# A change to a kernel

A Trainium2 kernel in Tile for eight cores. Each change is traced through the code before it is run; then its result is given, and at the end why.

## The inputs

From the reference program:

~~~python
D_MODEL = 1024
BATCH = 1
SEQ = 1024
DEPTH = 1
CTX_LEN = 256
GRID_W = 64
D_CONV = 1024
CONV_W = 3
N_HEADS = 8
DK = 64
DV = 128
D_MLSTM = N_HEADS * DV
D_FF = 4 * D_MODEL
CHUNK = 128
N_DIR = 2
N_BRANCH = 2
EPS = 1e-6
STATE_SPLITS = (N_HEADS * DK, D_MLSTM, N_DIR * N_HEADS, N_DIR * N_HEADS)
REST_SPLITS = (N_HEADS * DK, D_MLSTM, D_CONV, D_CONV, D_CONV, N_BRANCH * D_MODEL)
COL_SPLITS = STATE_SPLITS + REST_SPLITS
D_IN = sum(COL_SPLITS)
N_STATE_COLS = sum(STATE_SPLITS)
COL_OFFSETS = tuple(np.cumsum(COL_SPLITS)[:-1].tolist())
STATE_OFFSETS = tuple(np.cumsum(STATE_SPLITS)[:-1].tolist())
F_GATE_OFFSET = N_HEADS * DK + D_MLSTM + N_DIR * N_HEADS
kernel_name = "hybrid_conv_mlstm_prefix_dit"
_drawn_inputs = setup_float32
def setup_float32(seed: int = 0) -> dict:
    key = jax.random.key(0)
    ks = jax.random.split(key, 20)
    def nrm(k, shape, s):
        return jax.random.normal(k, shape, jnp.float32) * s
    b_in = nrm(ks[7], (DEPTH, D_IN), 0.02)
    b_in = b_in.at[:, F_GATE_OFFSET:F_GATE_OFFSET + N_DIR * N_HEADS].add(
        jnp.tile(jnp.linspace(3.0, 6.0, N_HEADS), N_DIR))
    return {
        "x": nrm(ks[0], (BATCH, SEQ, D_MODEL), 1.0),
        "c": nrm(ks[1], (BATCH, D_MODEL), 1.0),
        "ctx": nrm(ks[2], (BATCH, CTX_LEN, D_MODEL), 1.0),
        "c_ctx": nrm(ks[3], (D_MODEL,), 1.0),
        "w_mod": nrm(ks[4], (DEPTH, D_MODEL, 6 * D_MODEL), 0.5 * D_MODEL ** -0.5),
        "b_mod": nrm(ks[5], (DEPTH, 6 * D_MODEL), 0.02),
        "norm1_w": 1.0 + nrm(ks[6], (DEPTH, D_MODEL), 0.02),
        "w_in": nrm(ks[8], (DEPTH, D_MODEL, D_IN), D_MODEL ** -0.5),
        "b_in": b_in,
        "conv_w": nrm(ks[9], (DEPTH, CONV_W, D_CONV), 0.5),
        "mlstm_norm_w": 1.0 + nrm(ks[10], (DEPTH, D_MLSTM), 0.02),
        "w_conv_out": nrm(ks[11], (DEPTH, D_CONV, D_MODEL), D_CONV ** -0.5),
        "w_mlstm_out": nrm(ks[12], (DEPTH, D_MLSTM, D_MODEL), D_MLSTM ** -0.5),
        "w_out": nrm(ks[13], (DEPTH, D_MODEL, D_MODEL), D_MODEL ** -0.5),
        "norm2_w": 1.0 + nrm(ks[14], (DEPTH, D_MODEL), 0.02),
        "w_ff1": nrm(ks[15], (DEPTH, D_MODEL, D_FF), D_MODEL ** -0.5),
        "w_ff2": nrm(ks[16], (DEPTH, D_FF, D_MODEL), D_FF ** -0.5),
        "final_norm_w": 1.0 + nrm(ks[17], (D_MODEL,), 0.02),
    }
def setup_float32(seed=0):
    import zlib
    import numpy as np
    out = dict(_drawn_inputs(seed))
    spreads = {}
    factors = {'ctx': 24.792,
     'c_ctx': 27.344,
     'norm1_w': 6.798,
     'mlstm_norm_w': 64.0,
     'norm2_w': 48.784,
     'final_norm_w': 8.045,
     'w_mlstm_out': 3.082}
    for name, (base, spread) in spreads.items():
        noise = np.random.default_rng([zlib.crc32(name.encode()), seed]).standard_normal(out[name].shape)
        drawn = base * np.exp(spread * noise) if base else spread * noise
        out[name] = __import__('jax').numpy.asarray(drawn.astype(out[name].dtype))
    for name, factor in factors.items():
        out[name] = (out[name] * factor).astype(out[name].dtype)
    return out
def setup_inputs():
    return {k: jnp.asarray(v).astype(jnp.bfloat16) for k, v in setup_float32(0).items()}
~~~

## The kernel

This version passes the check below. Parts that the changes do not touch are left out, as marked.

~~~python
# ... lines 1 to 5 stand in the diff
ACT = mybir.ActivationFunctionType
ALU = mybir.AluOpType
P = 128
T = 1024
D = 1024
KD = 8
# ... lines 12 to 17 stand in the diff
        "conv_w": (None, None, EIGHT),
# ... lines 19 to 22 left out
def kernel(tc, ins, outs):
# ... lines 24 to 28 left out
    pid = nc.partition_id()
# ... lines 30 to 35 stand in the diff
        wp = pool("wp", 5)
        rot = pool("rot", 2)
        sm = pool("sm", 2)
        dram = es.enter_context(tc.tile_pool(name="dram", bufs=1, space=bass.MemoryType.DRAM))
        ps_mm = es.enter_context(tc.psum_pool(name="ps_mm", bufs=4))
        ps_tr = es.enter_context(tc.psum_pool(name="ps_tr", bufs=2))
        ps_sm = es.enter_context(tc.psum_pool(name="ps_sm", bufs=2))
        def mmt(shape, dt=F32, name="mm"):
            return ps_mm.tile(shape, dt, name=name, tag="mm")
        def trt(shape, dt=BF16, name="tr"):
            return ps_tr.tile(shape, dt, name=name, tag="tr")
        def smt(shape, dt=F32, name="sm"):
            return ps_sm.tile(shape, dt, name=name, tag="sm")
# ... lines 49 to 55 left out
        xst = big.tile([P, 10, D], BF16, name="xst", tag="xst")
        def load_x(i):
            src, r = (ctx, i) if i < 2 else (x, i - 2)
# ... lines 59 to 61 left out
        wmrg = big.tile([P, KD, 2, P], BF16, name="wmrg", tag="wmrg")
        wcv = big.tile([P, KD, 3, P], BF16, name="wcv", tag="wcv")
# ... lines 64 to 76 left out
        for s in range(3):
            nc.sync.dma_start(out=wcv[:, :, s, :], in_=w6[:, :, 1 + s, bass.ds(pid * P, P)])
        for s in range(2):
            nc.sync.dma_start(out=wmrg[:, :, s, :], in_=w6[:, :, 4 + s, bass.ds(pid * P, P)])
        def kview(w, half):
            return w.rearrange("(k p) n -> p k n", p=P)[:, :, half * 512:(half + 1) * 512]
        srcs = [kview(ins["w_conv_out"][0], hf) for hf in range(2)]
        srcs += [kview(ins["w_mlstm_out"][0], hf) for hf in range(2)]
# ... lines 85 to 99 stand in the diff
        xo = big.tile([P, D], BF16, name="xo")
# ... lines 101 to 107 stand in the diff
                                pattern=[[-1, P]], channel_multiplier=1)
        identb = cst.tile([P, P], BF16, name="identb")
        nc.gpsimd.tensor_copy(out=identb[:], in_=identf[:])
        onesb = cst.tile([1, P], BF16, name="onesb")
        nc.gpsimd.memset(onesb[:], 1.0)
        bm_row = cst.tile([1, 2, P], BF16, name="bm_row")
        bm_v = b_mod.rearrange("o (s d) -> o s d", d=D)
# ... lines 115 to 124 left out
        bmg = cst.tile([1, 2, P], BF16, name="bmg")
# ... lines 126 to 132 left out
        def rsqrt(dst, ss, n, scale):
            t = sm.tile([P, n], F32, name="rs_t", tag="rs_t")
            nc.gpsimd.tensor_scalar(out=t[:], in0=ss, scalar1=scale, scalar2=EPS, op0=ALU.mult, op1=ALU.add)
            nc.gpsimd.tensor_tensor(out=dst, in0=t[:], in1=halfneg[:, 0:n], op=ALU.pow)
        ps_v = trt([P, 16], BF16, name="ps_v")
        nc.tensor.transpose(ps_v[:], cv[:], identb[0:16, 0:16])
        ct = cst.tile([P, 16], F32, name="ct")
# ... lines 140 to 144 left out
        st = cst.tile([P, 2, KD], BF16, name="st")
# ... lines 146 to 156 left out
        xT = big.tile([P, KD, 1280], BF16, name="xT", tag="xT")
        ss = cst.tile([P, 10], F32, name="ss")
        rstd = cst.tile([P, 10], F32, name="rstd")
        def tok_T(i):
            tp = trt([P, KD, P], BF16, name="tp")
            for k in range(KD):
                nc.tensor.transpose(tp[:, k], xst[:, i, k * P:(k + 1) * P], identb[:])
            if i % 3 == 2:
                nc.scalar.copy(out=xT[:, :, i * P:(i + 1) * P], in_=tp[:])
            else:
# ... lines 167 to 175 stand in the diff
        nc.vector.tensor_copy(out=vt[:], in_=ps_w[:])
        nc.vector.tensor_copy(out=wr0[:, :, 256:260],
                              in_=wg[:].rearrange("p k (g h) -> p k g h", h=8)[:, :, :, bass.ds(pid, 1)].rearrange("p k g h -> p k (g h)"))
        nc.vector.tensor_copy(out=br[:, 256:260],
                              in_=bg[:].rearrange("p (g h) -> p g h", h=8)[:, :, bass.ds(pid, 1)].rearrange("p g h -> p (g h)"))
        nc.vector.tensor_scalar(out=wr0[:, :, 64:128], in0=wr0[:, :, 64:128], scalar1=0.125, scalar2=None, op0=ALU.mult)
        nc.vector.tensor_scalar(out=br[:, 64:128], in0=br[:, 64:128], scalar1=0.125, scalar2=None, op0=ALU.mult)
# ... lines 183 to 187 left out
        scl = cst.tile([P, 2, KD], F32, name="scl")
# ... lines 189 to 191 left out
        shb = cst.tile([P, 2, KD, 2], BF16, name="shb")
# ... lines 193 to 196 left out
        for a, dst, go, lo in ((1, wc, 192, 64), (0, wx, 256, 0)):
# ... lines 198 to 204 left out
        for a, lo, hi in ((1, 64, 260), (0, 0, 388)):
            pc = mmt([P, 388], name="pcb")
# ... lines 207 to 221 left out
        def proj_in(i):
# ... lines 223 to 242 left out
        def qk_T(g):
            nc.gpsimd.tensor_copy(out=zsb[:, 2 + 4 * g:6 + 4 * g, 0, 128:192], in_=zsb[:, 2 + 4 * g:6 + 4 * g, 0, 0:64])
            tq = trt([P, 2, 4, P], BF16, name="tq")
            for n in range(4):
                nc.tensor.transpose(tq[:, 0, n], zsb[:, 2 + 4 * g + n, 0, 0:128], identb[:])
            for n in range(4):
                nc.tensor.transpose(tq[:, 1, n], zsb[:, 2 + 4 * g + n, 0, 64:192], identb[:])
# ... lines 250 to 269 stand in the diff
        antif = cst.tile([P, P], F32, name="antif")
# ... lines 271 to 275 left out
        hsel = cst.tile([1, 2, P], F32, name="hsel")
# ... lines 277 to 290 stand in the diff
        nc.gpsimd.memset(MR[:], 0.0)
        MP = cst.tile([1, 2, 2, 12], F32, name="MP")
# ... lines 293 to 302 stand in the diff
                nc.tensor.matmul(pcc[:, s:s + 1], lhsT=wcv[:, k, s, :], rhs=shb[:, 0, k, 0:1], start=(k == 0), stop=(k == 7))
# ... lines 304 to 311 stand in the diff
        for lo, hi, cbt, off in ((0, 2, cbc, 192), (2, 10, cbx, 256)):
            nc.vector.tensor_add(out=G[:].rearrange("p g d i -> p (g d) i")[:, :, lo:hi], in0=gs[:].rearrange("p i g -> p g i")[:, :, lo:hi],
                                 in1=cbt[:, off:off + 4].unsqueeze(2).to_broadcast([P, 4, hi - lo]))
# ... lines 315 to 319 left out
        nc.scalar.activation(ef[:], af[:], ACT.Exp, scale=-1.0)
        lf1 = cst.tile([P, 64], F32, name="lf1")
# ... lines 322 to 387 stand in the diff
        nc.tensor.matmul(ps_g[:, 1], lhsT=ig, rhs=antif[:], start=True, stop=True)
        nc.tensor.matmul(ps_g[:, 2], lhsT=lf[:], rhs=identf[:], start=True, stop=True)
# ... lines 390 to 395 left out
        cm = cst.tile([64, P], F32, name="cm")
# ... lines 397 to 408 stand in the diff
        nc.vector.tensor_copy(out=crow[:, :, 1, 0:2], in_=pcr[:, :, 1, 0:2][:, :, ::-1])
        nc.vector.tensor_copy(out=crow[:, :, 1, 2:10], in_=pcr[:, :, 1, 2:10][:, :, ::-1])
        for d in range(2):
            nc.vector.tensor_tensor_scan(out=MP[:, 0, d, 1:11], data0=crow[:, 0, d], data1=crow[:, 1, d],
                                         initial=0.0, op0=ALU.max, op1=ALU.add)
        nc.vector.tensor_sub(out=MP[:, 1, :, 0:10], in0=MP[:, 0, :, 1:11], in1=crow[:, 1])
        nc.vector.tensor_copy(out=MR[:, :, 0, 0:10], in_=MP[:, :, 0, 0:10])
        nc.vector.tensor_copy(out=MR[:, :, 1, 0:2], in_=MP[:, :, 1, 0:2][:, :, ::-1])
# ... lines 417 to 423 stand in the diff
        for d in range(2):
            nc.tensor.matmul(ps_b[:, 128:138], lhsT=hsel[:, d], rhs=dif[:, d], start=(d == 0), stop=(d == 1))
        nc.vector.tensor_scalar(out=abm[:, 2], in0=cm[:], scalar1=ps_b[0:64, 138:139], scalar2=None, op0=ALU.max)
        abt = cst.tile([64, 3, P], F32, name="abt")
        nc.vector.tensor_copy(out=abt[0:32], in_=abm[0:32])
        nc.vector.tensor_copy(out=abt[32:64], in_=abm[32:64, :, ::-1])
# ... lines 430 to 440 stand in the diff
        Ev = E[:, 0:60].rearrange("p (q d j) -> p q d j", q=3, d=2)
        nc.vector.tensor_sub(out=Ev[:, 0], in0=cols[:, 0, :, 0:10], in1=mbv[:, 1, :, 0:10])
        nc.vector.tensor_sub(out=Ev[:, 1], in0=mbv[:, 0, :, 0:10], in1=cols[:, 2, :, 0:10])
        nc.vector.scalar_tensor_tensor(out=Ev[:, 2], in0=cols[:, 1, :, 0:10], scalar=-1.0, in1=cols[:, 2, :, 0:10], op0=ALU.mult, op1=ALU.subtract)
        nc.vector.tensor_scalar(out=Ev[:, 2], in0=Ev[:, 2], scalar1=88.0, scalar2=None, op0=ALU.min)
        nc.vector.tensor_copy(out=E[:, 60:70], in_=mb[:, 128:138])
# ... lines 447 to 466 stand in the diff
            for q in range(n):
                nc.tensor.matmul(ps_u[:, q], lhsT=kw[:, i0 + q].rearrange("p d k -> p (d k)"), rhs=zsb[:, i0 + q, 1, 0:129], start=True, stop=True)
# ... lines 469 to 482 stand in the diff
        nc.gpsimd.tensor_scalar(out=wnh[:], in0=vt[:, 19:20], scalar1=0.5, scalar2=None, op0=ALU.mult)
        tqs = trt([P, 8, P], BF16, name="tqs")
        for cc in range(8):
            nc.tensor.transpose(tqs[:, cc], qs[:, cc].rearrange("p d k -> p (d k)"), identb[:])
        qsT = big.tile([P, 8, P], BF16, name="qsT")
        nc.vector.tensor_copy(out=qsT[:], in_=tqs[:])
        Dt = big.tile([P, 8, 2, P], BF16, name="Dt", tag="wmod1")
        def dmat(cp):
            ps_d = mmt([P, 2, 2, P], name="ps_d")
            for n in range(2):
                cc = cp * 2 + n
                for d in range(2):
# ... lines 495 to 501 stand in the diff
            for n in range(4):
                nc.tensor.matmul(ps_s[:, n], lhsT=kqT[:, 4 * g + n, :], rhs=qT[:, 4 * g + n, :], start=True, stop=True)
            return ps_s
        hA = big.tile([P, 8, P], F32, name="hA", tag="rB")
# ... lines 506 to 508 left out
        def hout(cc):
            i = cc + 2
            ps_n = mmt([P, 2, 129], name="ps_n")
            nc.tensor.matmul(ps_n[:].rearrange("p d v -> p (d v)"), lhsT=qsT[:, cc], rhs=Cb[:, cc].rearrange("p d v -> p (d v)"),
                             start=True, stop=False)
            for d in range(2):
                nc.tensor.matmul(ps_n[:, d], lhsT=Dt[:, cc, d], rhs=zsb[:, i, 1, 0:129], start=False, stop=(d == 1))
            dn = sm.tile([P, 2], F32, name="dn", tag="dn")
# ... lines 517 to 522 stand in the diff
            hj = sm.tile([P, P], BF16, name="hj", tag="hj")
            nc.scalar.activation(hj[:], hA[:, cc], ACT.Square, accum_out=hss[:, cc:cc + 1])
        def hfin(g):
            sl = slice(4 * g, 4 * g + 4)
            rsqrt(hr[:, sl], hss[:, sl], 4, 1.0 / P)
            ty = trt([P, 4, P], BF16, name="ty")
            for n in range(4):
                cc = 4 * g + n
                nc.vector.scalar_tensor_tensor(out=y[:, cc], in0=hA[:, cc], scalar=hr[:, cc:cc + 1], in1=to1[:, cc, :], op0=ALU.mult, op1=ALU.mult)
# ... lines 532 to 573 stand in the diff
                for k in range(KD):
# ... lines 575 to 613 stand in the diff
        nc.vector.tensor_copy(out=mod2[:], in_=ps_2[:])
# ... lines 615 to 630 stand in the diff
            for f in range(4):
                for k in range(KD):
                    nc.tensor.matmul(pf[:, f], lhsT=wts[6 + nb][:, k, f * P:(f + 1) * P], rhs=h2T[:, k, :], start=(k == 0), stop=(k == 7))
            stream()
            rl = rot.tile([P, 512], F32, name="rl", tag="junk", bufs=1)
            pff = pf[:].rearrange("p f t -> p (f t)")
# ... lines 637 to 657 stand in the diff
~~~

## The check

Each version is built for the chip and then run in the instruction-level simulator with its race detector on. The run must end, and the outputs must be finite and agree with the reference within bounds. A version can fail by a data race, a semaphore race, a deadlock, NaN or inf, wrong values, a read of memory that it has not written, or a refusal by the build. The simulator fills memory that was never written with NaN and refuses most reads of bytes that still belong to an earlier tile. Tile gives a tile its slot at its first write; tiles of one tag take their slots in the order in which the code first writes them, while other ready work may be reordered; a deadlock over slots is found when the kernel is built. The race detector takes semaphore waits and drains, with what follows from them, as order. Queue order serves between TensorE's matmuls and transposes, except in the row-tile case below; on another engine it does not order a compute instruction's write after an earlier compute instruction's read, whatever the distance. It also counts as data races, when nothing orders them, two engines on one PSUM bank and 32-partition quadrant, reads included; two matmuls from different row tiles of one tiling mode into one bank and quadrant; and two Pool instructions in which different Q7 cores both read or both write the same 16 partitions, the cores being counted from each operand's start partition. A wait on an engine's compute instruction covers its earlier compute instructions. Most reads of SBUF or PSUM bytes last written under another tensor's name are refused, padding included.

## Change 1, to the kernel above

~~~diff
--- before.py
+++ after.py
@@ -1,5 +1,6 @@
 from contextlib import ExitStack
 from concourse import bass, mybir
+from concourse.libnrt import PhysicalAddress, get_dma_mask_from_physical, logical_to_physical_core_id
 from concourse.kernels.custom_comms.mesh import tile_mesh_allgather_device, tile_mesh_alltoall_device
 F32 = mybir.dt.float32
 BF16 = mybir.dt.bfloat16
@@ -12,6 +13,7 @@
 EPS = 1e-6
 BIG = -1.0e30
 GROUPS = [list(range(8))]
+NSLOT = 9
 EIGHT = ("core_a", "core_b", "hbm")
 def input_shard_spec():
     return {
@@ -30,6 +32,8 @@
     with ExitStack() as es:
         es.enter_context(nc.allow_non_contiguous_dma("sliced weights"))
         es.enter_context(nc.allow_low_precision("bf16 operands"))
+        ET = mybir.EngineType
+        es.enter_context(tc.manual_schedule(engines={ET.PE, ET.DVE, ET.Activation, ET.Pool, ET.SP}))
         pool = lambda name, bufs=1: es.enter_context(tc.sbuf_pool(name=name, bufs=bufs))
         cst = pool("cst")
         big = pool("big")
@@ -85,15 +89,15 @@
         srcs += [kview(ins["w_out"][0], hf) for hf in range(2)]
         srcs += [ins["w_ff1"][0].rearrange("(k p) n -> p k n", p=P)[:, :, nb * 512:(nb + 1) * 512] for nb in range(8)]
         srcs += [ins["w_ff2"][0][kq * 1024:(kq + 1) * 1024, hf * 512:(hf + 1) * 512].rearrange("(k p) n -> p k n", p=P)
-                 for kq in range(4) for hf in range(2)]
+                 for hf in range(2) for kq in range(4)]
         wts = []
-        def stream(n=1, at=None):
+        slots = [wp.tile([P, KD, 512], BF16, name=f"ws{i}", tag=f"ws{i}", bufs=1)[:] for i in range(5)]
+        def stream(n=1):
             for _ in range(n):
                 if len(wts) < len(srcs):
-                    t = wp.tile([P, KD, 512], BF16, name="wt", tag="wt") if at is None else at.pop(0)
-                    nc.sync.dma_start(out=t[:] if at is None else t, in_=srcs[len(wts)])
-                    wts.append(t if at is None else t)
-        stream(3)
+                    t = slots[len(wts) % NSLOT]
+                    nc.sync.dma_start(out=t, in_=srcs[len(wts)])
+                    wts.append(t)
         wmod2 = big.tile([P, KD, 4, P], BF16, name="wmod2", tag="wmod2")
         for s in range(4):
             nc.sync.dma_start(out=wmod2[:, :, s, :], in_=wm_v[:, :, 2 + s, bass.ds(pid * P, P)])
@@ -101,7 +105,7 @@
         nc.sync.dma_start(out=xo[:], in_=x[bass.ds(pid * P, P), :])
         fw = cst.tile([P, D], BF16, name="fw")
         nc.sync.dma_start(out=fw[:], in_=ins["final_norm_w"][:].rearrange("(o d) -> o d", o=1).to_broadcast([P, D]))
-        stream(2)
+        stream(5)
         identf = cst.tile([P, P], F32, name="identf")
         nc.gpsimd.memset(identf[:], 0.0)
         nc.gpsimd.affine_select(out=identf[:], in_=identf[:], compare_op=ALU.not_equal, fill=1.0, base=0,
@@ -167,9 +171,9 @@
                 nc.vector.tensor_copy(out=xT[:, :, i * P:(i + 1) * P], in_=tp[:])
             junk = rot.tile([P, D], BF16, name="junk", tag="junk", bufs=1)
             nc.scalar.activation(junk[:], xst[:, i, :], ACT.Square, accum_out=ss[:, i:i + 1])
-        for i in range(4):
+        for i in range(2):
             tok_T(i)
-        rsqrt(rstd[:, 0:4], ss[:, 0:4], 4, 1.0 / D)
+        rsqrt(rstd[:, 0:2], ss[:, 0:2], 2, 1.0 / D)
         ps_w = trt([P, 23], BF16, name="ps_w")
         nc.tensor.transpose(ps_w[:], vec[:], identb[0:23, 0:23])
         vt = cst.tile([P, 23], F32, name="vt")
@@ -250,20 +254,17 @@
             nc.vector.tensor_copy(out=qT[0:64, 4 * g:4 * g + 4, :], in_=tq[0:64, 0])
             nc.scalar.copy(out=kqT[:, 4 * g:4 * g + 4, :], in_=tq[:, 1])
         proj_in(0)
+        tok_T(2)
+        proj_in(1)
+        tok_T(3)
+        rsqrt(rstd[:, 2:4], ss[:, 2:4], 2, 1.0 / D)
+        proj_in(2)
         tok_T(4)
-        proj_in(1)
+        proj_in(3)
         tok_T(5)
-        proj_in(2)
+        rsqrt(rstd[:, 4:6], ss[:, 4:6], 2, 1.0 / D)
+        proj_in(4)
         tok_T(6)
-        proj_in(3)
-        tok_T(7)
-        rsqrt(rstd[:, 4:8], ss[:, 4:8], 4, 1.0 / D)
-        proj_in(4)
-        tok_T(8)
-        proj_in(5)
-        tok_T(9)
-        rsqrt(rstd[:, 8:10], ss[:, 8:10], 2, 1.0 / D)
-        proj_in(6)
         nc.gpsimd.dma_start(out=bmg[:], in_=bi_v[:, 4:6, bass.ds(pid * P, P)])
         bm2_row = cst.tile([1, 4, P], BF16, name="bm2_row")
         nc.gpsimd.dma_start(out=bm2_row[:], in_=bm_v[:, 2:6, bass.ds(pid * P, P)])
@@ -277,14 +278,16 @@
         nc.gpsimd.memset(hsel[:], 0.0)
         nc.gpsimd.memset(hsel[:, 0, 0:64], 1.0)
         nc.gpsimd.memset(hsel[:, 1, 64:128], 1.0)
-        negib = cst.tile([64, 64], BF16, name="negib")
-        nc.gpsimd.tensor_scalar(out=negib[:], in0=identf[0:64, 0:64], scalar1=-1.0, scalar2=None, op0=ALU.mult)
+        negib = cst.tile([P, 64], BF16, name="negib")
+        nc.gpsimd.tensor_scalar(out=negib[:], in0=identf[:, 0:64], scalar1=-1.0, scalar2=None, op0=ALU.mult)
         mask = cst.tile([P, 2, P], BF16, name="mask")
         nc.gpsimd.memset(mask[:], 0.0)
         nc.gpsimd.affine_select(out=mask[:, 0], in_=mask[:, 0], compare_op=ALU.is_ge, fill=BIG, base=0,
                                 pattern=[[1, P]], channel_multiplier=-1)
         nc.gpsimd.affine_select(out=mask[:, 1], in_=mask[:, 1], compare_op=ALU.is_ge, fill=BIG, base=0,
                                 pattern=[[-1, P]], channel_multiplier=1)
+        Mb = cst.tile([P, 3, P], BF16, name="Mb")
+        nc.gpsimd.memset(Mb[:], 0.0)
         G = cst.tile([P, 2, 2, 32], F32, name="G")
         nc.gpsimd.memset(G[:], 0.0)
         MR = cst.tile([1, 2, 2, 32], F32, name="MR")
@@ -293,10 +296,19 @@
         nc.gpsimd.memset(MP[:], 0.0)
         Cb = big.tile([P, 8, 2, 129], BF16, name="Cb")
         nc.gpsimd.memset(Cb[:], 0.0)
+        proj_in(5)
+        tok_T(7)
+        rsqrt(rstd[:, 6:8], ss[:, 6:8], 2, 1.0 / D)
+        qk_T(0)
+        proj_in(6)
+        tok_T(8)
         proj_in(7)
-        qk_T(0)
+        tok_T(9)
+        rsqrt(rstd[:, 8:10], ss[:, 8:10], 2, 1.0 / D)
+        wl1 = big.tile([P, 2, KD, 640], BF16, name="wl1", tag="xst")
+        slots += [wl1[:, 0, :, 0:512], wl1[:, 1, :, 0:512]]
+        stream(2)
         proj_in(8)
-        proj_in(9)
         pcc = smt([P, 3], name="pcc")
         for s in range(3):
             for k in range(KD):
@@ -304,8 +316,59 @@
         cc3 = cst.tile([P, 3], F32, name="cc3")
         nc.vector.tensor_add(out=cc3[:], in0=pcc[:], in1=vt[:, 20:23])
         for k in range(KD):
-            eng = nc.gpsimd if k % 2 else nc.vector
-            eng.tensor_scalar(out=wcv[:, k], in0=wcv[:, k], scalar1=scl[:, 0, k:k + 1], scalar2=None, op0=ALU.mult)
+            nc.vector.tensor_scalar(out=wcv[:, k], in0=wcv[:, k], scalar1=scl[:, 0, k:k + 1], scalar2=None, op0=ALU.mult)
+        snd_ag = big.tile([P, 8, 3, P], BF16, name="snd_ag")
+        rcv_ag = big.tile([P, 8, 3, P], BF16, name="rcv_ag")
+        rB = big.tile([P, 2, 512], F32, name="rB", tag="rB")
+        conv_ps = {}
+        def rstd_rows(hh):
+            pr = mmt([P, 4, P], name="pr")
+            for n in range(4):
+                for v in range(2):
+                    nc.tensor.matmul(pr[:, n], lhsT=rh[:, v, hh * 4 + n:hh * 4 + n + 1].to_broadcast([P, P]), rhs=identb[:],
+                                     start=(v == 0), stop=(v == 1))
+            nc.scalar.copy(out=rB[:, hh], in_=pr[:].rearrange("p n t -> p (n t)"))
+        def conv_mm(hh, s):
+            pc = mmt([P, 512], name="pc")
+            for k in range(KD):
+                nc.tensor.matmul(pc[:], lhsT=wcv[:, k, s, :], rhs=xT[:, k, 256 + hh * 512:256 + hh * 512 + 512], start=(k == 0), stop=(k == 7))
+            t = rot.tile([P, 512], BF16, name="ct", tag=f"ct{s}")
+            nc.vector.tensor_mul(out=t[:], in0=pc[:], in1=rB[:, hh])
+            conv_ps[hh, s] = t
+        def conv_fin(hh):
+            gcs = rot.tile([P, 512], BF16, name="gcs", tag="gcs", bufs=1)
+            nc.scalar.activation(gcs[:], conv_ps[hh, 1][:], ACT.Identity, bias=cc3[:, 1:2])
+            u = rot.tile([P, 8, 64], BF16, name="u", tag="u", bufs=1)
+            nc.vector.scalar_tensor_tensor(out=u[:].rearrange("p r w -> p (r w)"), in0=conv_ps[hh, 0][:], scalar=cc3[:, 0:1], in1=gcs[:],
+                                           op0=ALU.add, op1=ALU.mult)
+            a2 = rot.tile([P, 8, 64], F32, name="a2", tag="junk", bufs=1)
+            nc.scalar.activation(a2[:], u[:], ACT.Copy, scale=vt[:, 17:18])
+            nc.vector.scalar_tensor_tensor(out=a2[:, :, 1:64], in0=u[:, :, 0:63], scalar=vt[:, 16:17], in1=a2[:, :, 1:64], op0=ALU.mult, op1=ALU.add)
+            nc.vector.scalar_tensor_tensor(out=a2[:, :, 0:63], in0=u[:, :, 1:64], scalar=vt[:, 18:19], in1=a2[:, :, 0:63], op0=ALU.mult, op1=ALU.add)
+            gbs = rot.tile([P, 512], BF16, name="gbs", tag="gbs", bufs=1)
+            nc.scalar.activation(gbs[:], conv_ps[hh, 2][:], ACT.Identity, bias=cc3[:, 2:3])
+            nc.gpsimd.tensor_mul(out=snd_ag[:, hh * 4:(hh + 1) * 4, 0, :], in0=gbs[:].rearrange("p (s t) -> p s t", t=P),
+                                 in1=a2[:].rearrange("p (s r) w -> p s (r w)", s=4))
+        def merge_const():
+            pm = mmt([P, 256], name="pm")
+            for k in range(KD):
+                nc.tensor.matmul(pm[:], lhsT=shb[:, 0, k, 0:1].to_broadcast([P, P]), rhs=wmrg[:, k].rearrange("p s d -> p (s d)"), start=(k == 0), stop=False)
+            nc.tensor.matmul(pm[:], lhsT=onesb[:], rhs=bmg[:].rearrange("o s d -> o (s d)"), start=False, stop=True)
+            t = cst.tile([P, 256], F32, name="cbm")
+            nc.scalar.copy(out=t[:], in_=pm[:])
+            for k in range(KD):
+                nc.vector.tensor_scalar(out=wmrg[:, k], in0=wmrg[:, k], scalar1=scl[:, 0, k:k + 1], scalar2=None, op0=ALU.mult)
+            return t
+        def merge_mm(cc):
+            pg = mmt([P, 256], name="pg")
+            for k in range(KD):
+                nc.tensor.matmul(pg[:], lhsT=xT[:, k, (cc + 2) * P:(cc + 3) * P], rhs=wmrg[:, k].rearrange("p s d -> p (s d)"),
+                                 start=(k == 0), stop=(k == 7))
+            t = sm.tile([P, 256], F32, name="mg", tag="mg")
+            nc.vector.scalar_tensor_tensor(out=t[:], in0=pg[:], scalar=rstd[:, cc + 2:cc + 3], in1=cbm[:], op0=ALU.mult, op1=ALU.add)
+            nc.scalar.activation(snd_ag[:, cc, 1:3].rearrange("p s d -> p (s d)"), t[:], ACT.Tanh, scale=0.5)
+        cbm = merge_const()
+        proj_in(9)
         gs = cst.tile([P, 10, 4], F32, name="gs")
         nc.vector.tensor_add(out=gs[:], in0=graw[:, :, 0:4], in1=graw[:, :, 4:8])
         nc.vector.tensor_mul(out=gs[:], in0=gs[:], in1=rstd[:].unsqueeze(2).to_broadcast([P, 10, 4]))
@@ -322,66 +385,13 @@
         nc.scalar.activation(lf1[:], ef[:], ACT.Ln, bias=1.0)
         lf = cst.tile([P, 64], F32, name="lf")
         nc.vector.scalar_tensor_tensor(out=lf[:], in0=fg, scalar=0.0, in1=lf1[:], op0=ALU.min, op1=ALU.subtract)
-        snd_a = big.tile([P, 8, P], BF16, name="snd_a")
-        rcv_a = big.tile([P, 8, P], BF16, name="rcv_a")
-        snd_g = big.tile([P, 8, 2, P], BF16, name="snd_g")
-        rcv_g = big.tile([P, 8, 2, P], BF16, name="rcv_g")
+        qk_T(1)
         rh = cst.tile([P, 2, 8], BF16, name="rh")
         nc.vector.tensor_copy(out=rh[:, 0], in_=rstd[:, 2:10])
         nc.vector.tensor_sub(out=rh[:, 1], in0=rstd[:, 2:10], in1=rh[:, 0])
-        rB = big.tile([P, 2, 512], F32, name="rB", tag="rB")
-        conv_ps = {}
-        def rstd_rows(hh):
-            pr = mmt([P, 4, P], name="pr")
-            for n in range(4):
-                for v in range(2):
-                    nc.tensor.matmul(pr[:, n], lhsT=rh[:, v, hh * 4 + n:hh * 4 + n + 1].to_broadcast([P, P]), rhs=identb[:],
-                                     start=(v == 0), stop=(v == 1))
-            nc.scalar.copy(out=rB[:, hh], in_=pr[:].rearrange("p n t -> p (n t)"))
-        def conv_mm(hh, s):
-            pc = mmt([P, 512], name="pc")
-            for k in range(KD):
-                nc.tensor.matmul(pc[:], lhsT=wcv[:, k, s, :], rhs=xT[:, k, 256 + hh * 512:256 + hh * 512 + 512], start=(k == 0), stop=(k == 7))
-            t = rot.tile([P, 512], BF16, name="ct", tag=f"ct{s}")
-            nc.vector.tensor_mul(out=t[:], in0=pc[:], in1=rB[:, hh])
-            conv_ps[hh, s] = t
-        def conv_fin(hh):
-            gcs = rot.tile([P, 512], BF16, name="gcs", tag="gcs", bufs=1)
-            nc.scalar.activation(gcs[:], conv_ps[hh, 1][:], ACT.Identity, bias=cc3[:, 1:2])
-            u = rot.tile([P, 8, 64], BF16, name="u", tag="u", bufs=1)
-            nc.vector.scalar_tensor_tensor(out=u[:].rearrange("p r w -> p (r w)"), in0=conv_ps[hh, 0][:], scalar=cc3[:, 0:1], in1=gcs[:],
-                                           op0=ALU.add, op1=ALU.mult)
-            a2 = rot.tile([P, 8, 64], F32, name="a2", tag="junk", bufs=1)
-            nc.scalar.activation(a2[:], u[:], ACT.Copy, scale=vt[:, 17:18])
-            nc.vector.scalar_tensor_tensor(out=a2[:, :, 1:64], in0=u[:, :, 0:63], scalar=vt[:, 16:17], in1=a2[:, :, 1:64], op0=ALU.mult, op1=ALU.add)
-            nc.vector.scalar_tensor_tensor(out=a2[:, :, 0:63], in0=u[:, :, 1:64], scalar=vt[:, 18:19], in1=a2[:, :, 0:63], op0=ALU.mult, op1=ALU.add)
-            gbs = rot.tile([P, 512], BF16, name="gbs", tag="gbs", bufs=1)
-            nc.scalar.activation(gbs[:], conv_ps[hh, 2][:], ACT.Identity, bias=cc3[:, 2:3])
-            nc.gpsimd.tensor_mul(out=snd_a[:, hh * 4:(hh + 1) * 4, :].rearrange("p s t -> p (s t)"), in0=gbs[:],
-                                 in1=a2[:].rearrange("p r w -> p (r w)"))
-        def merge_const():
-            pm = mmt([P, 256], name="pm")
-            for k in range(KD):
-                nc.tensor.matmul(pm[:], lhsT=shb[:, 0, k, 0:1].to_broadcast([P, P]), rhs=wmrg[:, k].rearrange("p s d -> p (s d)"), start=(k == 0), stop=False)
-            nc.tensor.matmul(pm[:], lhsT=onesb[:], rhs=bmg[:].rearrange("o s d -> o (s d)"), start=False, stop=True)
-            t = cst.tile([P, 256], F32, name="cbm")
-            nc.scalar.copy(out=t[:], in_=pm[:])
-            for k in range(KD):
-                nc.gpsimd.tensor_scalar(out=wmrg[:, k], in0=wmrg[:, k], scalar1=scl[:, 0, k:k + 1], scalar2=None, op0=ALU.mult)
-            return t
-        def merge_mm(cc):
-            pg = mmt([P, 256], name="pg")
-            for k in range(KD):
-                nc.tensor.matmul(pg[:], lhsT=xT[:, k, (cc + 2) * P:(cc + 3) * P], rhs=wmrg[:, k].rearrange("p s d -> p (s d)"),
-                                 start=(k == 0), stop=(k == 7))
-            t = sm.tile([P, 256], F32, name="mg", tag="mg")
-            nc.vector.scalar_tensor_tensor(out=t[:], in0=pg[:], scalar=rstd[:, cc + 2:cc + 3], in1=cbm[:], op0=ALU.mult, op1=ALU.add)
-            nc.scalar.activation(snd_g[:, cc].rearrange("p s d -> p (s d)"), t[:], ACT.Tanh, scale=0.5)
         rstd_rows(0)
-        cbm = merge_const()
-        qk_T(1)
+        rstd_rows(1)
         conv_mm(0, 0)
-        conv_mm(0, 1)
         ig = G[:, 0].rearrange("p d j -> p (d j)")
         ps_g = smt([64, 4, P], name="ps_g")
         nc.tensor.matmul(ps_g[:, 0], lhsT=ig, rhs=identf[:], start=True, stop=True)
@@ -397,12 +407,10 @@
         nc.vector.tensor_tensor_scan(out=abm[:, 1], data0=onesf[:], data1=rows[:, 1], initial=0.0, op0=ALU.mult, op1=ALU.add)
         nc.vector.tensor_sub(out=abm[:, 0], in0=rows[:, 0], in1=abm[:, 1])
         nc.vector.tensor_tensor_scan(out=cm[:], data0=abm[:, 0], data1=abm[:, 0], initial=BIG, op0=ALU.max, op1=ALU.max)
-        conv_mm(0, 2)
-        rstd_rows(1)
+        conv_mm(0, 1)
         ps_c = smt([1, 2, 64], name="ps_c")
         nc.tensor.matmul(ps_c[:, 0], lhsT=cm[:, 127:128], rhs=identf[0:64, 0:64], start=True, stop=True)
         nc.tensor.matmul(ps_c[:, 1], lhsT=abm[:, 1, 127:128], rhs=identf[0:64, 0:64], start=True, stop=True)
-        conv_mm(1, 0)
         crow = cst.tile([1, 2, 2, 10], F32, name="crow")
         pcr = ps_c[:].rearrange("o s (d j) -> o s d j", d=2)
         nc.vector.tensor_copy(out=crow[:, :, 0, :], in_=pcr[:, :, 0, 0:10])
@@ -417,7 +425,7 @@
         nc.vector.tensor_copy(out=MR[:, :, 1, 2:10], in_=MP[:, :, 1, 2:10][:, :, ::-1])
         dif = cst.tile([1, 2, 10], F32, name="dif")
         nc.vector.tensor_sub(out=dif[:], in0=MP[:, 0, :, 0:10], in1=MP[:, 1, :, 0:10])
-        conv_mm(1, 1)
+        conv_mm(0, 2)
         ps_b = smt([P, 139], name="ps_b")
         nc.tensor.matmul(ps_b[:, 0:128], lhsT=onesf[0:1, :], rhs=MR[:].rearrange("o s d j -> o (s d j)"), start=True, stop=True)
         nc.tensor.matmul(ps_b[0:64, 138:139], lhsT=MR[:, 0].rearrange("o d j -> o (d j)"), rhs=onesf[0:1, 0:1], start=True, stop=True)
@@ -430,11 +438,10 @@
         mb = cst.tile([P, 138], F32, name="mb")
         nc.scalar.copy(out=mb[:], in_=ps_b[:, 0:138])
         mbv = mb[:, 0:128].rearrange("p (s d j) -> p s d j", s=2, d=2)
-        conv_mm(1, 2)
+        conv_mm(1, 0)
         ps_k = smt([P, 3, 64], name="ps_k")
         for q in range(3):
             nc.tensor.matmul(ps_k[:, q], lhsT=abt[:, q], rhs=identf[0:64, 0:64], start=True, stop=True)
-        merge_mm(0)
         cols = cst.tile([P, 3, 2, 32], F32, name="cols")
         nc.scalar.copy(out=cols[:].rearrange("p q d j -> p q (d j)"), in_=ps_k[:])
         E = cst.tile([P, 70], F32, name="E")
@@ -447,20 +454,20 @@
         EX = cst.tile([P, 70], F32, name="EX")
         nc.scalar.activation(EX[:], E[:], ACT.Exp)
         EXv = EX[:, 0:60].rearrange("p (q d j) -> p q d j", q=3, d=2)
-        Mb = cst.tile([64, 3, P], BF16, name="Mb")
         Mr = cst.tile([64, 2, P], F32, name="Mr")
-        nc.gpsimd.tensor_copy(out=Mb[:, 0], in_=abt[:, 2])
-        nc.gpsimd.tensor_sub(out=Mr[:, 0], in0=abt[:, 2], in1=Mb[:, 0])
-        nc.gpsimd.tensor_copy(out=Mb[:, 1], in_=Mr[:, 0])
-        nc.gpsimd.tensor_sub(out=Mb[:, 2], in0=Mr[:, 0], in1=Mb[:, 1])
+        nc.gpsimd.tensor_copy(out=Mb[0:64, 0], in_=abt[:, 2])
+        nc.gpsimd.tensor_sub(out=Mr[:, 0], in0=abt[:, 2], in1=Mb[0:64, 0])
+        nc.gpsimd.tensor_copy(out=Mb[0:64, 1], in_=Mr[:, 0])
+        nc.gpsimd.tensor_sub(out=Mb[0:64, 2], in0=Mr[:, 0], in1=Mb[0:64, 1])
         kw = big.tile([P, 1600], BF16, name="kw", tag="wc")[:, 0:1280].rearrange("p (i d k) -> p i d k", i=10, d=2)
         nc.vector.tensor_mul(out=kw, in0=zsb[:, :, 0, 64:128].unsqueeze(2).to_broadcast([P, 10, 2, 64]),
                              in1=EXv[:, 0].rearrange("p d j -> p j d").unsqueeze(3).to_broadcast([P, 10, 2, 64]))
         qs = big.tile([P, 8, 2, 64], BF16, name="qs", tag="qs")
         nc.gpsimd.tensor_mul(out=qs[:], in0=zsb[:, 2:10, 0, 0:64].unsqueeze(2).to_broadcast([P, 8, 2, 64]),
                              in1=EXv[:, 1, :, 2:10].rearrange("p d j -> p j d").unsqueeze(3).to_broadcast([P, 8, 2, 64]))
+        conv_mm(1, 1)
         conv_fin(0)
-        merge_mm(1)
+        conv_mm(1, 2)
         U = big.tile([P, 1536], F32, name="U", tag="wcv")[:, 0:1290].rearrange("p (j v) -> p j v", v=129)
         for i0, n in ((0, 2), (2, 3), (5, 3), (8, 2)):
             ps_u = smt([P, 3, 129], name="ps_u")
@@ -469,14 +476,27 @@
             nc.scalar.copy(out=U[0:64, i0:i0 + n, :], in_=ps_u[0:64, 0:n])
             p1 = 0 if i0 == 0 else 12 - i0 - n
             nc.scalar.copy(out=U[64:128, p1:p1 + n, :][:, ::-1, :], in_=ps_u[64:128, 0:n])
-        merge_mm(2)
         for j in range(1, 9):
             nc.vector.scalar_tensor_tensor(out=U[:, j], in0=U[:, j - 1], scalar=EX[:, 60 + j:61 + j], in1=U[:, j], op0=ALU.mult, op1=ALU.add)
         nc.gpsimd.tensor_copy(out=Cb[0:64, :, 0, :], in_=U[0:64, 1:9, :])
         nc.scalar.copy(out=Cb[64:128, :, 1, :], in_=U[64:128, 1:9, :][:, ::-1, :])
-        conv_fin(1)
-        for cc in range(3, 6):
+        for cc in range(8):
             merge_mm(cc)
+            if cc == 1:
+                conv_fin(1)
+        tile_mesh_alltoall_device(tc, rcv_ag[:].rearrange("p r s d -> p r (s d)"), snd_ag[:].rearrange("p r s d -> p r (s d)"), replica_groups=GROUPS)
+        wl2 = big.tile([P, 2, KD, 640], BF16, name="wl2", tag="xT")
+        slots += [wl2[:, 0, :, 0:512], wl2[:, 1, :, 0:512]]
+        stream(2)
+        ps_m2 = smt([1, 512], name="ps_m2")
+        for k in range(KD):
+            nc.tensor.matmul(ps_m2[:], lhsT=st[:, 0, k:k + 1], rhs=wmod2[:, k].rearrange("p s d -> p (s d)"),
+                             start=(k == 0), stop=False)
+        nc.tensor.matmul(ps_m2[:], lhsT=onesb[:, 0:1], rhs=bm2_row[:].rearrange("o s d -> o (s d)"), start=False, stop=True)
+        m2s = cst.tile([1, 512], F32, name="m2s")
+        nc.vector.tensor_copy(out=m2s[:], in_=ps_m2[:])
+        m2d = dram.tile([8, 4, P], F32, name="m2d")
+        tile_mesh_allgather_device(tc, m2d[:].rearrange("r s p -> r (s p)"), m2s[:], "R a f -> S (R a) f", replica_groups=GROUPS)
         snd_b = big.tile([P, 8, P], BF16, name="snd_b")
         rcv_b = big.tile([P, 8, P], BF16, name="rcv_b")
         wnh = cst.tile([P, 1], F32, name="wnh")
@@ -495,7 +515,7 @@
                     nc.tensor.matmul(ps_d[:, n, d], lhsT=identb[:], rhs=mask[:, d, :], start=True, stop=False)
                     r = d * 32 + cc + 2
                     for v in range(3):
-                        nc.tensor.matmul(ps_d[:, n, d], lhsT=negib[:, r:r + 1].to_broadcast([64, P]), rhs=Mb[:, v, :], start=False, stop=(v == 2))
+                        nc.tensor.matmul(ps_d[:, n, d], lhsT=negib[:, r:r + 1].to_broadcast([P, P]), rhs=Mb[:, v, :], start=False, stop=(v == 2))
                     nc.scalar.activation(Dt[:, cc, d], ps_d[:, n, d], ACT.Exp, bias=cols[:, 0, d, cc + 2:cc + 3])
         def smat(g):
             ps_s = smt([P, 4, P], name="ps_s")
@@ -517,6 +537,8 @@
             nc.vector.scalar_tensor_tensor(out=dn[:], in0=ps_n[:, :, 128], scalar=-1.0, in1=EXv[:, 2, :, i], op0=ALU.mult, op1=ALU.max)
             nc.vector.tensor_max(out=dn[:], in0=dn[:], in1=ps_n[:, :, 128])
             nc.vector.reciprocal(out=dn[:], in_=dn[:])
+            return ps_n, dn
+        def hout2(cc, ps_n, dn):
             hf = sm.tile([P, P], F32, name="hf", tag="hf")
             nc.scalar.mul(out=hf[:], in_=ps_n[:, 0, 0:128], mul=dn[:, 0:1])
             nc.vector.scalar_tensor_tensor(out=hA[:, cc], in0=ps_n[:, 1, 0:128], scalar=dn[:, 1:2], in1=hf[:], op0=ALU.mult, op1=ALU.add)
@@ -532,42 +554,34 @@
                 nc.tensor.transpose(ty[:, n], y[:, cc], identb[:])
             nc.scalar.mul(out=snd_b[:, sl, :], in_=ty[:], mul=wnh[:])
         nc.gpsimd.tensor_scalar(out=to1[:], in0=to1[:], scalar1=1.0, scalar2=None, op0=ALU.add)
-        for g in range(2):
-            ps_s = smat(g)
-            for cp in (2 * g, 2 * g + 1):
-                dmat(cp)
-                nc.vector.tensor_mul(out=Dt[:, 2 * cp:2 * cp + 2], in0=Dt[:, 2 * cp:2 * cp + 2],
-                                     in1=ps_s[:, 2 * (cp % 2):2 * (cp % 2) + 2].unsqueeze(2).to_broadcast([P, 2, 2, P]))
-            if g == 0:
-                merge_mm(6)
-                merge_mm(7)
-                tile_mesh_alltoall_device(tc, rcv_a[:], snd_a[:], replica_groups=GROUPS)
-                tile_mesh_alltoall_device(tc, rcv_g[:].rearrange("p r s d -> p r (s d)"), snd_g[:].rearrange("p r s d -> p r (s d)"), replica_groups=GROUPS)
-            for n in range(4):
-                hout(4 * g + n)
-            if g == 1:
+        def dpair(cp, ps_s):
+            dmat(cp)
+            nc.vector.tensor_mul(out=Dt[:, 2 * cp:2 * cp + 2], in0=Dt[:, 2 * cp:2 * cp + 2],
+                                 in1=ps_s[:, 2 * (cp % 2):2 * (cp % 2) + 2].unsqueeze(2).to_broadcast([P, 2, 2, P]))
+        ps_s0 = smat(0)
+        dpair(0, ps_s0)
+        ps_s1 = smat(1)
+        dpair(1, ps_s0)
+        held = None
+        for cc in range(8):
+            got = (cc,) + hout(cc)
+            if cc in (1, 3):
+                dpair(2 + cc // 2, ps_s1)
+            if held:
+                hout2(*held)
+            if cc == 5:
                 hfin(0)
+            held = got
+        hout2(*held)
         hfin(1)
         tile_mesh_alltoall_device(tc, rcv_b[:], snd_b[:], replica_groups=GROUPS)
-        for tag in ("xst", "xT"):
-            wl = big.tile([P, 2, KD, 640], BF16, name="wl" + tag, tag=tag)
-            stream(2, [wl[:, 0, :, 0:512], wl[:, 1, :, 0:512]])
-        ps_m2 = smt([1, 512], name="ps_m2")
-        for k in range(KD):
-            nc.tensor.matmul(ps_m2[:], lhsT=st[:, 0, k:k + 1], rhs=wmod2[:, k].rearrange("p s d -> p (s d)"),
-                             start=(k == 0), stop=False)
-        nc.tensor.matmul(ps_m2[:], lhsT=onesb[:, 0:1], rhs=bm2_row[:].rearrange("o s d -> o (s d)"), start=False, stop=True)
-        m2s = cst.tile([1, 512], F32, name="m2s")
-        nc.vector.tensor_copy(out=m2s[:], in_=ps_m2[:])
-        m2d = dram.tile([8, 4, P], F32, name="m2d")
-        tile_mesh_allgather_device(tc, m2d[:].rearrange("r s p -> r (s p)"), m2s[:], "R a f -> S (R a) f", replica_groups=GROUPS)
         g12 = big.tile([P, 2, KD, P], F32, name="g12", tag="zsb")
-        nc.scalar.dma_start(out=g12[:, 0], in_=m2d[:, 0, :].unsqueeze(0).to_broadcast([P, KD, P]))
-        nc.scalar.dma_start(out=g12[:, 1], in_=m2d[:, 3, :].unsqueeze(0).to_broadcast([P, KD, P]))
+        nc.gpsimd.dma_start(out=g12[:, 0], in_=m2d[:, 0, :].unsqueeze(0).to_broadcast([P, KD, P]))
+        nc.gpsimd.dma_start(out=g12[:, 1], in_=m2d[:, 3, :].unsqueeze(0).to_broadcast([P, KD, P]))
         m2r = cst.tile([16, P], F32, name="m2r")
-        nc.scalar.dma_start(out=m2r[0:8, :], in_=m2d[:, 1, :])
-        nc.scalar.dma_start(out=m2r[8:16, :], in_=m2d[:, 2, :])
-        def proj(lhsT_of, w0, name):
+        nc.gpsimd.dma_start(out=m2r[0:8, :], in_=m2d[:, 1, :])
+        nc.gpsimd.dma_start(out=m2r[8:16, :], in_=m2d[:, 2, :])
+        def proj(lhsT_of, w0, name, after=None):
             pss = []
             for half in range(2):
                 ps = mmt([P, 512], name=name)
@@ -575,39 +589,44 @@
                     nc.tensor.matmul(ps[:], lhsT=lhsT_of(k), rhs=wts[w0 + half][:, k, :], start=(k == 0), stop=(k == 7))
                 pss.append(ps)
                 stream()
+                if after:
+                    after(half, ps)
             return pss
         m = big.tile([P, D], BF16, name="m", tag="m2")
-        pa = proj(lambda k: rcv_a[:, k, :], 0, "psY")
         ma = big.tile([P, 12, P], F32, name="ma", tag="wcv")[:, 0:8]
-        for hf in range(2):
-            nc.vector.scalar_tensor_tensor(out=ma[:, hf * 4:hf * 4 + 4, :], in0=rcv_g[:, hf * 4:hf * 4 + 4, 0, :], scalar=1.0,
-                                           in1=pa[hf][:].rearrange("p (r d) -> p r d", d=P), op0=ALU.add, op1=ALU.mult)
-        pb = proj(lambda k: rcv_b[:, k, :], 2, "psY")
         mbt = big.tile([P, 1552], F32, name="mbt", tag="wr0")[:, 0:1024].rearrange("p (r d) -> p r d", d=P)
-        for hf in range(2):
-            nc.vector.scalar_tensor_tensor(out=mbt[:, hf * 4:hf * 4 + 4, :], in0=rcv_g[:, hf * 4:hf * 4 + 4, 1, :], scalar=1.0,
-                                           in1=pb[hf][:].rearrange("p (r d) -> p r d", d=P), op0=ALU.add, op1=ALU.mult)
+        mT = big.tile([P, KD, P], BF16, name="mT", tag="T2")
+        def gate_a(hf, ps):
+            nc.vector.scalar_tensor_tensor(out=ma[:, hf * 4:hf * 4 + 4, :], in0=rcv_ag[:, hf * 4:hf * 4 + 4, 1, :], scalar=1.0,
+                                           in1=ps[:].rearrange("p (r d) -> p r d", d=P), op0=ALU.add, op1=ALU.mult)
+        def gate_b(hf, ps):
+            nc.vector.scalar_tensor_tensor(out=mbt[:, hf * 4:hf * 4 + 4, :], in0=rcv_ag[:, hf * 4:hf * 4 + 4, 2, :], scalar=1.0,
+                                           in1=ps[:].rearrange("p (r d) -> p r d", d=P), op0=ALU.add, op1=ALU.mult)
             nc.vector.tensor_add(out=m[:, hf * 512:(hf + 1) * 512], in0=ma[:, hf * 4:hf * 4 + 4, :].rearrange("p r d -> p (r d)"),
                                  in1=mbt[:, hf * 4:hf * 4 + 4, :].rearrange("p r d -> p (r d)"))
-        mT = big.tile([P, KD, P], BF16, name="mT", tag="T2")
-        tm = trt([P, KD, P], BF16, name="tm")
-        for k in range(KD):
-            nc.tensor.transpose(tm[:, k], m[:, k * P:(k + 1) * P], identb[:])
-        nc.vector.tensor_scalar(out=mT[:], in0=tm[:], scalar1=0.5, scalar2=None, op0=ALU.mult)
-        po = proj(lambda k: mT[:, k, :], 4, "psO")
+        proj(lambda k: rcv_ag[:, k, 0, :], 0, "psY", gate_a)
+        proj(lambda k: rcv_b[:, k, :], 2, "psY", gate_b)
+        for hf in range(2):
+            tm = trt([P, 4, P], BF16, name="tm")
+            for k in range(4):
+                nc.tensor.transpose(tm[:, k], m[:, (hf * 4 + k) * P:(hf * 4 + k + 1) * P], identb[:])
+            nc.scalar.activation(mT[:, hf * 4:hf * 4 + 4], tm[:], ACT.Copy, scale=0.5)
         x1 = big.tile([P, D], F32, name="x1", tag="wmod1")
-        for hf in range(2):
+        s4 = cst.tile([P, 4], F32, name="s4")
+        def res1(hf, ps):
             sl = slice(hf * 512, hf * 512 + 512)
-            nc.vector.tensor_mul(out=x1[:, sl], in0=po[hf][:], in1=g12[:, 0].rearrange("p k d -> p (k d)")[:, sl])
+            nc.vector.tensor_mul(out=x1[:, sl], in0=ps[:], in1=g12[:, 0].rearrange("p k d -> p (k d)")[:, sl])
             nc.vector.tensor_add(out=x1[:, sl], in0=x1[:, sl], in1=xo[:, sl])
-        def row_rstd(src, name):
             junk = rot.tile([P, D], BF16, name="junk", tag="junk", bufs=1)
-            ss = sm.tile([P, 1], F32, name=name + "s")
-            nc.scalar.activation(junk[:], src, ACT.Square, accum_out=ss[:])
+            nc.scalar.activation(junk[:, 0:512], x1[:, sl], ACT.Square, accum_out=s4[:, hf:hf + 1])
+        def row_rstd(c0, name):
+            sq = sm.tile([P, 1], F32, name=name + "s")
+            nc.gpsimd.tensor_add(out=sq[:], in0=s4[:, c0:c0 + 1], in1=s4[:, c0 + 1:c0 + 2])
             r = sm.tile([P, 1], F32, name=name)
-            rsqrt(r[:], ss[:], 1, 1.0 / D)
+            rsqrt(r[:], sq[:], 1, 1.0 / D)
             return r
-        r2 = row_rstd(x1[:], "r2")
+        proj(lambda k: mT[:, k, :], 4, "psO", res1)
+        r2 = row_rstd(0, "r2")
         ps_2 = smt([P, 16], name="ps_2")
         nc.tensor.matmul(ps_2[:], lhsT=m2r[:], rhs=identf[0:16, 0:16], start=True, stop=True)
         mod2 = cst.tile([P, 16], F32, name="mod2")
@@ -615,16 +634,19 @@
         s2 = cst.tile([P, 8], F32, name="s2")
         nc.vector.scalar_tensor_tensor(out=s2[:], in0=mod2[:, 8:16], scalar=1.0, in1=vt[:, 8:16], op0=ALU.add, op1=ALU.mult)
         xn2 = big.tile([P, D], BF16, name="xn2", tag="m2")
-        nc.vector.tensor_scalar(out=xn2[:], in0=x1[:], scalar1=r2[:], scalar2=None, op0=ALU.mult)
+        nc.scalar.mul(out=xn2[:, 0:512], in_=x1[:, 0:512], mul=r2[:])
+        nc.vector.tensor_scalar(out=xn2[:, 512:1024], in0=x1[:, 512:1024], scalar1=r2[:], scalar2=None, op0=ALU.mult)
         h2T = big.tile([P, KD, P], BF16, name="h2T", tag="T2")
-        th2 = trt([P, KD, P], BF16, name="th2")
-        for k in range(KD):
-            nc.tensor.transpose(th2[:, k], xn2[:, k * P:(k + 1) * P], identb[:])
-        for k in range(KD):
-            if k % 2:
-                nc.vector.tensor_scalar(out=h2T[:, k], in0=th2[:, k], scalar1=s2[:, k:k + 1], scalar2=mod2[:, k:k + 1], op0=ALU.mult, op1=ALU.add)
-            else:
-                nc.scalar.activation(h2T[:, k], th2[:, k], ACT.Identity, scale=s2[:, k:k + 1], bias=mod2[:, k:k + 1])
+        for hf in range(2):
+            th2 = trt([P, 4, P], BF16, name="th2")
+            for k in range(4):
+                nc.tensor.transpose(th2[:, k], xn2[:, (hf * 4 + k) * P:(hf * 4 + k + 1) * P], identb[:])
+            for k in range(4):
+                kk = hf * 4 + k
+                if k != 1:
+                    nc.vector.tensor_scalar(out=h2T[:, kk], in0=th2[:, k], scalar1=s2[:, kk:kk + 1], scalar2=mod2[:, kk:kk + 1], op0=ALU.mult, op1=ALU.add)
+                else:
+                    nc.scalar.activation(h2T[:, kk], th2[:, k], ACT.Identity, scale=s2[:, kk:kk + 1], bias=mod2[:, kk:kk + 1])
         uT = big.tile([P, 32, P], BF16, name="uT", tag="wmod2")
         for nb in range(8):
             pf = mmt([P, 4, P], name="pf")
@@ -637,21 +659,43 @@
             nc.scalar.activation(rl[:], pff, ACT.Relu)
             nc.vector.scalar_tensor_tensor(out=uT[:, nb * 4:nb * 4 + 4, :].rearrange("p f t -> p (f t)"), in0=pff, scalar=0.0, in1=rl[:],
                                            op0=ALU.max, op1=ALU.mult)
-        pz = [mmt([P, 512], name="pz") for _ in range(2)]
-        for kq in range(4):
-            for hf in range(2):
+        x2 = big.tile([P, D], F32, name="x2", tag="wmrg")
+        fin = big.tile([P, D], BF16, name="fin", tag="m2")
+        xw = big.tile([P, 1024], F32, name="xw", tag="rB")[:, 0:512]
+        for hf in range(2):
+            sl = slice(hf * 512, hf * 512 + 512)
+            pz = mmt([P, 512], name="pz")
+            for kq in range(4):
                 for k in range(KD):
-                    nc.tensor.matmul(pz[hf][:], lhsT=uT[:, kq * 8 + k, :], rhs=wts[14 + kq * 2 + hf][:, k, :], start=(kq == 0 and k == 0),
+                    nc.tensor.matmul(pz[:], lhsT=uT[:, kq * 8 + k, :], rhs=wts[14 + hf * 4 + kq][:, k, :], start=(kq == 0 and k == 0),
                                      stop=(kq == 3 and k == 7))
                 stream()
-        x2 = big.tile([P, D], F32, name="x2", tag="wmrg")
-        for hf in range(2):
-            sl = slice(hf * 512, hf * 512 + 512)
-            nc.vector.tensor_mul(out=x2[:, sl], in0=pz[hf][:], in1=g12[:, 1].rearrange("p k d -> p (k d)")[:, sl])
+            nc.vector.tensor_mul(out=x2[:, sl], in0=pz[:], in1=g12[:, 1].rearrange("p k d -> p (k d)")[:, sl])
             nc.vector.tensor_add(out=x2[:, sl], in0=x2[:, sl], in1=x1[:, sl])
-        r3 = row_rstd(x2[:], "r3")
-        fin = big.tile([P, D], BF16, name="fin", tag="m2")
-        nc.vector.scalar_tensor_tensor(out=fin[:], in0=x2[:], scalar=r3[:], in1=fw[:], op0=ALU.mult, op1=ALU.mult)
+            junk = rot.tile([P, D], BF16, name="junk", tag="junk", bufs=1)
+            nc.scalar.activation(junk[:, 0:512], x2[:, sl], ACT.Square, accum_out=s4[:, 2 + hf:3 + hf])
+            if hf == 0:
+                nc.vector.tensor_mul(out=xw, in0=x2[:, sl], in1=fw[:, sl])
+        r3 = row_rstd(2, "r3")
+        nc.scalar.mul(out=fin[:, 0:512], in_=xw, mul=r3[:])
+        nc.vector.scalar_tensor_tensor(out=fin[:, 512:1024], in0=x2[:, 512:1024], scalar=r3[:], in1=fw[:, 512:1024], op0=ALU.mult, op1=ALU.mult)
         every = big.tile([P, 10, D], BF16, name="every", tag="xT")[:, 0:8]
-        tile_mesh_allgather_device(tc, every, fin[:], "R p f -> S p R f", replica_groups=GROUPS)
-        nc.sync.dma_start(out=out[0].rearrange("(r p) d -> p r d", p=P), in_=every)
+        out_v = out[0].rearrange("(r p) d -> p r d", p=P)
+        with tc.collective(replica_groups=GROUPS, shared_outs=[every], sems=1) as cc:
+            (recv,) = cc.sems
+            phys = [logical_to_physical_core_id(lg, 0, trn_type="TRN2") for lg in range(8)]
+            n_in = sum(bin(get_dma_mask_from_physical(p, phys[0])).count("1") for p in phys[1:])
+            for arm in tc.SwitchCoreId([ET.Pool], n=512):
+                rank = arm.logical % 8
+                if rank:
+                    src = int(arm) % 128
+                    dst = logical_to_physical_core_id(arm.logical - rank, arm.node_id_4, trn_type="TRN2")
+                    pa = PhysicalAddress.from_phys(dst, node_id=arm.node_id_4)
+                    mask = get_dma_mask_from_physical(src, dst)
+                    cc.remote_dma(every[:, rank, :], fin[:], remote_sem=recv, pid=pa.pnc, routing_id=pa.rid, dma_engine_mask=mask)
+                else:
+                    cc.wait_entry_barrier(synchronizes=[every])
+                    cc.wait_inc(recv, n_in, acquire=[every])
+        with tc.If(pid == 0):
+            nc.sync.dma_start(out=out_v[:, 1:8], in_=every[:, 1:8])
+            nc.scalar.dma_start(out=out_v[:, 0], in_=fin[:])
~~~

### Trace

1. Hunks in order.
- Imports, `NSLOT = 9`.
- `tc.manual_schedule` over five engines.
- Weights: five tags `ws0`..`ws4` replace tag `wt`; `stream` indexes `slots[len(wts) % NSLOT]`; the `w_ff2` order is swapped.
- `tok_T`, `rsqrt` and `proj_in` are interleaved anew; `wl1` (tag `xst`) and `wl2` (tag `xT`) are filled earlier.
- `negib` and `Mb` grow to 128 partitions.
- `snd_ag`/`rcv_ag` replace four buffers; one alltoall replaces two; conv and merge work move; the m2 allgather comes before the `rcv_b` exchange.
- `hout` is split with `hout2` one trip later; `dpair` is new.
- Gates and residual run per half through `after`; sums go to `s4`.
- The second FF runs half by half; the last allgather becomes a send to core 0, which alone writes `out`.

2. Weight slots. There are 6 + 8 + 8 = 22 sources. `stream(5)` fills indices 0..4 from five slots. The first `slots +=` makes seven entries and `stream(2)` fills 5, 6; the second makes nine and `stream(2)` fills 7, 8. No index passes the list's end. In `proj(..., 0)`, half 0 reads `wts[0]`, then `stream()` puts index 9 in slot 0. The six projection halves load 9..14 into slots 0..5, each just read. FF1 trip nb reads `wts[6 + nb]` and loads 15 + nb into slot (6 + nb) % 9: trip 0 gives slot 6, trip 3 slot 0 (holding index 9, just read), trip 6 loads 21 into slot 3 (index 12, just read). Each overwrite follows its last reader in the text.

3. Does the `w_ff2` index match? The new list is `for hf in range(2) for kq in range(4)` from index 14, and the reader takes `wts[14 + hf * 4 + kq]`. For hf 1, kq 3 both give 21. It matches.

4. Are `xst` and `xT` dead when reused? The last reader of `xst` is `tok_T(9)`, and `wl1` follows it. The readers of `xT` are `proj_in`, `conv_mm` and `merge_mm`; `merge_mm(7)` precedes `wl2`. Sizes: 2·8·640·2 = 20480 bytes, as 10·1024·2 and 8·1280·2. The views `[:, 0, :, 0:512]` are written by DMA and only those bytes are read.

5. Does the new front order read anything early? `rstd` 0:2 precedes `proj_in(0)`; 2:4 precedes `proj_in(2)`; 4:6 precedes `proj_in(4)` and `proj_in(5)`; 6:8 precedes `proj_in(6)`; 8:10 precedes `proj_in(8)`. `tok_T(i)` always comes before `proj_in(i)`: `tok_T(6)` is before `proj_in(5)`, `tok_T(9)` just after `proj_in(7)`. The body of `proj_in` is left out. `qk_T(0)` takes `zsb` 2..5, after `proj_in(5)`; `qk_T(1)` takes 6..9, after `proj_in(9)`.

6. Names and closures: `merge_const()` runs before `rh` exists, but uses `shb`, `wmrg`, `bmg`, `scl` only. The `bmg` DMA is issued earlier in the text. `rstd_rows` is called after `rh` is written. `cbm` is bound before the first `merge_mm`.

7. Fixed order and slots: can an engine wait on something later in the text? Under a fixed order a cycle needs a tile whose slot is released by later work. `ct0`, `ct1`, `ct2` have two buffers and two halves each. `U` (tag `wcv`, 6144 bytes both) comes after `conv_mm(1, 2)`, the last `wcv` reader. `hA` (tag `rB`) is written after that as well. `gcs`, `u`, `gbs` and `junk` each end inside one `conv_fin`. No such tile appears here.

8. The `hout` loop. At trip 0: `hout(0)`, nothing held. Trip 1: `hout(1)`, `dpair(2)`, `hout2(0)`. Live in tag `mm`: `ps_n` for 0, `ps_n` for 1 and one `ps_d`, so three of four. `dn` has two slots: 0 and 1 are live, and `dn` for 2 comes after `hout2(0)` releases the first. Trip 3 has the same shape with `dpair(3)`. `ps_s0` and `ps_s1` fill both slots of tag `sm` in `ps_sm`; `ps_m2` was copied out before, and `ps_2` comes after both end.

9. Is `Dt` ready? `dpair(0)` gives 0, 1; `dpair(1)` 2, 3; `dpair(2)` at trip 1 gives 4, 5, read at trip 4; `dpair(3)` at trip 3 gives 6, 7. `hfin(0)` at cc = 5 follows `hout2(4)`, so `hA` 0..3 are done. After the loop `hout2(*held)` covers 7, then `hfin(1)`. Complete.

10. `negib` at 128 rows: rows 64..127 of `identf[:, 0:64]` are zero, and `Mb` rows 64..127 are set to zero by the Pool memset before the 0:64 writes. r = d·32 + cc + 2 is at most 41. The contraction gives -Mb[r] as before, with no NaN from unwritten rows.

11. `snd_ag`: `conv_fin` writes slot 0 for receivers 0..3 and 4..7, `merge_mm(cc)` slots 1:3 for each cc; all precede the alltoall. The new `a2` view with s = 4 splits 8 rows into 4 × 2, 2·64 = 128 columns, as `gbs` does. Pool operands are all SBUF. Receivers read `rcv_ag[:, k, 0, :]`, then gates 1 and 2. Buffer space: 6 + 6 KiB replaces 2 + 2 + 4 + 4.

12. Tail arithmetic. `m` is written per half by `gate_b` with `ma` written in the earlier `proj`. The two `tm` tiles carry 4 blocks each; 0.5 stays, on the ScalarE copy. `s4` gets columns 0, 1, then 2, 3, and `row_rstd` adds two SBUF columns on Pool. `xw` holds x2·fw for half 0 and is multiplied by `r3`; half 1 multiplies all at once. `xw` takes tag `rB` after `hfin(1)`. `fin` takes `m2` after the `xn2` transposes. ScalarE scale by a [P, 1] operand is among what the Trainium skill's page "ScalarE: Activation LUTs" allows.

13. PSUM sharing: each half of `th2` is read by VectorE and ScalarE in one bank. The skill's PSUM page calls that a collision if simultaneous; the tiles are ordinary pool tiles, whose same-bank accesses of two engines Tile orders, and `manual_schedule` prints no removal of that.

14. The last exchange. Rank r sends `fin` to `every[:, rank, :]` of core 0, r = 1..7; core 0 waits for `n_in`, the sum of mask bits over the seven senders, with the same function and argument order as the sender. It then reads only `every[:, 1:8]`, and writes block 0 from its own `fin`. All seven read blocks have a writer.

15. Can a send land while core 0 still reads `wl2` under `every`? `every` is a `shared_outs`, and the barrier is named explicitly only in the rank 0 arm. Whether `cc.remote_dma` waits for the receiver's ready signal is inside the builder; the printed lines show no failure, and an explicit wait only where no send exists fits a send that waits itself. This stays the weak point.

16. Only core 0 writes `out`. The earlier version wrote the same whole result from every core; whether the check looks at one shared `out` is not printed. All eight row blocks are covered by the two DMAs, on disjoint slices.

17. Weighing: slots, schedules, indices and operands close. The riskiest new access is the remote write into `every[:, rank, :]`; it rests on `shared_outs=[every]` with `cc.wait_inc(recv, n_in, acquire=[every])`. A race there is the chief alternative, unwritten output on other cores the next. The forecast is a pass.

Verdict before the run: it passes the check (chance of passing: 70 in 100).

### Result

The version passed the check.

## Why change 1 passed

A near version read memory that it had not written, or went out of bounds:

~~~text
concourse.bass_interp.WorkerFailure: Worker process crashed during simulation: 2 (exit code 1), 3 (exit code 1), 4 (exit code 1), 6 (exit code 1), 7 (exit code 1), 8 (exit code 1)
Worker 2 raised RuntimeError: Attempt to read data for sbuf tensor every_1842 (id: 207) accessed memory that's potentially conflicting with
- xT_236 (line 161, id: 36)
- wl2_1051 (line 488, id: 136)
(The other workers' errors are in this exception's `raised`, and on stderr.)
~~~

From that version to this one:

~~~diff
--- before.py
+++ after.py
@@ -697,4 +697,5 @@
                     cc.wait_entry_barrier(synchronizes=[every])
                     cc.wait_inc(recv, n_in, acquire=[every])
-        nc.sync.dma_start(out=out_v[:, 1:8], in_=every[:, 1:8])
-        nc.scalar.dma_start(out=out_v[:, 0], in_=fin[:])
+        with tc.If(pid == 0):
+            nc.sync.dma_start(out=out_v[:, 1:8], in_=every[:, 1:8])
+            nc.scalar.dma_start(out=out_v[:, 0], in_=fin[:])
~~~

The likeliest place to break was the end: only core 0 receives into `every`. Each other rank sends its own `fin` with `cc.remote_dma(every[:, rank, :], fin[:], ...)`, so on those cores nothing writes `every` under that name. The tile has tag `xT`, whose bytes earlier belonged to `xT` and then to `wl2`. By the check's stated rule, most reads of bytes last written under another tensor's name are refused, and this DMA's read of `every` is one of them.

The line that keeps it right is `with tc.If(pid == 0):` around both output DMAs. The near version issued `nc.sync.dma_start(out=out_v[:, 1:8], in_=every[:, 1:8])` on every core. Its message says just this: worker 2 reads `every_1842` over bytes that conflict with `xT_236` and `wl2_1051`. The crash list names six workers (2, 3, 4, 6, 7, 8); only worker 2's error is printed.

On core 0 the blocks 1 to 7 are filled by ranks 1 to 7, and the read waits for them: `cc.wait_inc(recv, n_in, acquire=[every])` executes nothing itself, but it holds this core's later reads of `every` until the count, and after the join a dependent waits for the largest announced total. Block 0 never passes through `every`; it goes out of `fin`. `cc.wait_entry_barrier(synchronizes=[every])` names `every` in the receiving arm; how it orders the reuse of the bytes against the peers' sends is not printed.

On a chip. No chip run of this version is shown, and a pass in the simulator leaves that open.

The trace in hindsight. The forecast was right. Steps 14 and 16 decide it: all seven received blocks have a writer on core 0, and only core 0 writes `out`. The trace did not say why the guard matters: on the other seven cores `every` holds `wl2` and `xT` bytes, so the unguarded read is refused. Step 8's counts hold. Step 11 holds too: 8·3·128·2 is 6144 bytes, against 2048 and 4096. Step 6 is false in one word: `merge_const()` does not use `shb`, `wmrg`, `bmg` and `scl` "only", since it also reads `onesb`; that tile is written near the start, so the conclusion stands. Step 5 rested on the left-out body of `proj_in`, steps 13 and 15 on the builder's unseen behaviour. The pass settles, in the simulator, step 15's doubt about the send into `every` and step 16's about output on other cores.

To carry over. When an allgather becomes a send to one core, check that every later read of the receive buffer is confined to that core, since on the others the reused bytes still belong to earlier tiles.
